# A change to a kernel

A Trainium2 kernel in Tile for eight cores. Each change is traced through the code before it is run; then its result is given, and at the end why.

## The inputs

From the reference program:

~~~python
D_MODEL = 1024
BATCH = 1
SEQ = 256
DEPTH = 2
CTX_LEN = 256
GRID_W = 64
N_MOD = 6
CONV_DIM = 512
CONV_K = 31
MLA_HEADS = 8
Q_LORA = 384
KV_LORA = 256
QK_NOPE = 64
QK_ROPE = 32
V_HEAD = 64
QK_HEAD = QK_NOPE + QK_ROPE
AXIS_PAIRS = QK_ROPE // 4
ROPE_THETA = 10000.0
SOFTMAX_SCALE = 1.0 / math.sqrt(QK_HEAD)
Q_BLOCK = 128
GMLP_DIM = 512
GMLP_GROUPS = 8
GMLP_GROUP_DIM = GMLP_DIM // GMLP_GROUPS
CHUNK = 128
N_BRANCH = 3
COL_Q = 2 * CONV_DIM
COL_KV = COL_Q + Q_LORA
COL_KR = COL_KV + KV_LORA
COL_GM = COL_KR + QK_ROPE
COL_GATE = COL_GM + 2 * GMLP_DIM
IN_DIM = COL_GATE + N_BRANCH * D_MODEL
D_FF = 2816
N_EXPERTS = 8
TOP_K = 2
D_FF_EXPERT = 3584
MOE_BLOCK = 128
N_DENSE_LAYERS = (DEPTH + 1) // 2
N_MOE_LAYERS = DEPTH // 2
RMS_EPS = 1e-6
LN_EPS = 1e-5
kernel_name = "hybrid_conv_mla_gmlp_moe_dit"
~~~

The reference program's inputs, by name, type and shape, before any split over the cores:

~~~text
x: bfloat16 [1, 256, 1024]
c: bfloat16 [1, 1024]
ctx: bfloat16 [1, 256, 1024]
c_ctx: bfloat16 [1024]
w_mod: bfloat16 [2, 1024, 6144]
b_mod: bfloat16 [2, 6144]
norm_g: bfloat16 [2, 4, 1024]
w_in: bfloat16 [2, 1024, 5792]
b_gate: bfloat16 [2, 3072]
conv_dw: bfloat16 [2, 31, 512]
conv_db: bfloat16 [2, 512]
conv_ln_g: bfloat16 [2, 512]
conv_ln_b: bfloat16 [2, 512]
w_conv_out: bfloat16 [2, 512, 1024]
q_norm_g: bfloat16 [2, 384]
w_uq: bfloat16 [2, 384, 768]
kv_norm_g: bfloat16 [2, 256]
w_ukv: bfloat16 [2, 256, 1024]
w_attn_out: bfloat16 [2, 512, 1024]
gmlp_ln_g: bfloat16 [2, 512]
gmlp_ln_b: bfloat16 [2, 512]
w_spatial: bfloat16 [2, 8, 128, 128]
b_spatial: bfloat16 [2, 8, 128]
w_gmlp_out: bfloat16 [2, 512, 1024]
w_out: bfloat16 [2, 1024, 1024]
ffn_w13: bfloat16 [1, 1024, 5632]
ffn_w2: bfloat16 [1, 2816, 1024]
router_w: bfloat16 [1, 1024, 8]
moe_w13: bfloat16 [1, 8, 1024, 7168]
moe_w2: bfloat16 [1, 8, 3584, 1024]
~~~

## The kernel

This version passes the check below. Parts that the changes do not touch are left out, as marked.

~~~python
import math
from contextlib import ExitStack
import numpy as np
import ml_dtypes
import concourse.bass as bass
from concourse import mybir
BF = mybir.dt.bfloat16
F32 = mybir.dt.float32
HF = mybir.dt.float16
AF = mybir.ActivationFunctionType
OP = mybir.AluOpType
AX = mybir.AxisListType
GROUPS = [list(range(8))]
ALL = ("core_a", "core_b", "hbm")
EPS_RMS = 1e-6
EPS_LN = 1e-5
SM_SCALE = 1.0 / math.sqrt(96.0)
def input_shard_spec():
    return {
        "x": (None, None, ALL),
        "ctx": (None, None, ALL),
        "norm_g": (None, None, ALL),
# ... lines 23 to 60 left out
def _slots():
    c = np.zeros((1, 264), np.float32)
    c[0, 0:256] = np.arange(256)
    c[0, 256:264] = np.arange(8)
    return c.astype(np.float16)
def _rope():
    t = np.arange(256)
    inv = (10000.0 ** (-np.arange(8, dtype=np.float32) / 8)).astype(np.float32)
    ang = np.stack([(t // 64).astype(np.float32)[:, None] * inv, (t % 64).astype(np.float32)[:, None] * inv])
    cs = np.zeros((128, 256), np.float32)
    for i in range(32):
        b, half, j = i // 16, (i % 16) // 8, i % 8
        cs[64 + i] = np.cos(ang[b, :, j])
        cs[96 + i] = np.sin(ang[b, :, j]) * (-1.0 if half == 0 else 1.0)
    return cs
class K:
    pass
def kernel(tc, ins, outs):
    nc = tc.nc
    V, S, G, T = nc.vector, nc.scalar, nc.gpsimd, nc.tensor
# ... lines 81 to 84 left out
    with tc.sbuf_pool(name="wp", bufs=1) as wp, tc.sbuf_pool(name="ap", bufs=1) as ap, \
# ... lines 86 to 89 left out
        def mm_tile():
            return pm.tile([128, 512], F32, name="mm", tag="mm")
        def sm_tile(shape=(128, 512), dt=F32):
            return psm.tile(list(shape), dt, name="smt", tag="smt")
        cst = wp.tile([128, 646], BF, name="cst")
        ident = cst[:, 0:128]
        nc.scalar.dma_start(out=cst[:], in_=consts_d[:, :])
        id16 = wp.tile([128, 128], HF, name="id16")
# ... lines 98 to 105 left out
        ET = mybir.EngineType
        crow = tp.tile([32, 128], BF, name="crow", tag="oT")
        nc.scalar.dma_start(out=crow[0:8, :], in_=ins["c"][0].rearrange("(k p) -> k p", p=128))
        nc.scalar.dma_start(out=crow[8:16, :], in_=ins["c_ctx"].rearrange("(k p) -> k p", p=128))
        x_sb = wp.tile([128, 4, 128], BF, name="x_sb")
# ... lines 111 to 113 left out
        L = [K(), K()]
        bulk = []
        def dep(inst, after):
            if after is not None:
                tc.add_manual_dep(inst.ins, after.ins.name, mybir.DependencyInfo(mybir.DependencyClass.Sync, mybir.DependencyReason.DATA), reason="pace")
        def big(out, in_, after=None, depth=4):
            d = nc.sync.dma_start(out=out, in_=in_)
            dep(d, after)
            if len(bulk) >= depth:
                dep(d, bulk[-depth])
            bulk.append(d)
            return d
        def load_mod(l, ms, after=None):
            k = L[l]
            if not hasattr(k, "wmod"):
                k.wmod = wq.tile([128, 8, 6, 128], BF, name="wmod", tag="wmod")
            src = ins["w_mod"][l].rearrange("(k p) (m n) -> p k m n", p=128, m=6)
            for m in ms:
                for q in range(2):
                    big(k.wmod[:, 4 * q:4 * q + 4, m, :], src[:, 4 * q:4 * q + 4, m, bass.ds(pid * 128, 128)], after)
        def load_small(l):
            k = L[l]
            v = wp.tile([48, 128], BF, name=f"vrow{l}")
# ... lines 137 to 149 left out
            k.gln = wp.tile([128, 2, 64], BF, name=f"gln{l}")
            q.dma_start(out=k.gln[:, 0, :], in_=ins["gmlp_ln_g"][l:l + 1, :].to_broadcast([128, 64]))
            q.dma_start(out=k.gln[:, 1, :], in_=ins["gmlp_ln_b"][l:l + 1, :].to_broadcast([128, 64]))
            k.bs = wp.tile([1, 128], BF, name=f"bs{l}")
            q.dma_start(out=k.bs[:], in_=ins["b_spatial"][l])
            k.ws = wp.tile([128, 128], BF, name=f"ws{l}")
            q.dma_start(out=k.ws[:], in_=ins["w_spatial"][l, 0])
        def cols_small(l):
            k = L[l]
            ps = psm.tile([128, 512], BF, name="smt", tag="smt")
            T.transpose(ps[:, 0:48], k.vrow[:], ident[0:48, 0:48])
            k.vc = wp.tile([128, 48], BF, name=f"vcol{l}")
            V.tensor_copy(k.vc[:], ps[:, 0:48])
            k.cvf = wp.tile([64, 3], F32, name=f"cvf{l}")
            V.tensor_copy(k.cvf[:], ps[0:64, 24:27])
            k.cvh = wp.tile([64, 2], F32, name=f"cvh{l}")
            V.tensor_scalar(k.cvh[:], ps[0:64, 25:27], 0.5, None, op0=OP.mult)
            V.tensor_scalar(k.vc[:, 0:16], ps[:, 0:16], 0.5, None, op0=OP.mult)
            k.gown = wp.tile([128, 1], F32, name=f"gown{l}")
            V.tensor_copy(k.gown[:], ps[:, 40:41])
            k.dwT, k.bmod, k.ng, k.bgate = k.vc[:, 0:16], k.vc[:, 27:33], k.vc[:, 33:37], k.vc[:, 37:40]
        def load_win(l, after=None, tiles=range(6)):
            k = L[l]
            if not hasattr(k, "win"):
                k.win = wq.tile([128, 8, 768], BF, name="win", tag="win")
                G.memset(k.win[:, :, 48:64], 0.0)
            src = ins["w_in"][l].rearrange("(k p) n -> p k n", p=128)
            w = k.win
            def ld(dst, off, n, dyn=True):
                big(w[:, :, dst:dst + n], src[:, :, bass.ds(pid * n + off, n)] if dyn else src[:, :, off:off + n], after)
            for t in tiles:
                if t == 0:
                    ld(0, 1024, 48)
                    ld(64, 1408, 32)
                    ld(96, 1664, 32, False)
                elif t == 1:
                    ld(128, 1696, 64)
                    ld(192, 2208, 64)
                elif t == 2:
                    ld(256, 0, 64)
                    ld(320, 512, 64)
                else:
                    for q in range(2):
                        big(w[:, 4 * q:4 * q + 4, 128 * t:128 * t + 128], src[:, 4 * q:4 * q + 4, bass.ds(pid * 128 + 2720 + 1024 * (t - 3), 128)], after)
        def load_mid(l, after=None):
            k = L[l]
            k.wuq = wp.tile([48, 8, 128], BF, name="wuq", tag="wuq")
            big(k.wuq[:, :, 0:96], ins["w_uq"][l].rearrange("(r p) n -> p r n", p=48), after)
            k.wukv = wp.tile([128, 8, 128], BF, name="wukv", tag="wukv")
            big(k.wukv[64:96], ins["w_ukv"][l].rearrange("(r p) n -> p r n", p=32), after)
            k.wcg = wp.tile([128, 8, 128], BF, name="wcg", tag="wcg")
            big(k.wcg[0:64], ins["w_conv_out"][l].rearrange("(r p) n -> p r n", p=64), after)
            big(k.wcg[64:128], ins["w_gmlp_out"][l].rearrange("(r p) n -> p r n", p=64), after)
            k.wao = wp.tile([64, 8, 128], BF, name="wao", tag="wao")
            big(k.wao[:], ins["w_attn_out"][l].rearrange("(r p) n -> p r n", p=64), after)
            k.wo = wp.tile([128, 8, 128], BF, name="wo", tag="wo")
            for q in range(2):
                big(k.wo[:, 4 * q:4 * q + 4], ins["w_out"][l].rearrange("(r p) n -> p r n", p=128)[:, 4 * q:4 * q + 4], after)
        def load_ffn(after=None):
            k = L[0]
            k.w13 = mo.tile([128, 8, 2, 352], BF, name="w13f", tag="mw13")
            src = ins["ffn_w13"][0].rearrange("(k p) (h n) -> p k h n", p=128, h=2)
            for h in range(2):
                for q in range(2):
                    big(k.w13[:, 4 * q:4 * q + 4, h, :], src[:, 4 * q:4 * q + 4, h, bass.ds(pid * 352, 352)], after)
            k.w2 = mo.tile([128, 3, 1024], BF, name="w2f", tag="mw2")
            big(k.w2[:, 0:2, :], ins["ffn_w2"][0, 0:256].rearrange("(t p) n -> p t n", p=128), after)
            big(k.w2[0:96, 2, :], ins["ffn_w2"][0, 256:352], after)
        moe_w13 = {}
        moe_w2 = {}
        w13src = ins["moe_w13"][0].rearrange("e (k p) (h n) -> e p k h n", p=128, h=2)
        def load_expert(e, after=None):
            t = mo.tile([128, 8, 2, 448], BF, name="mw13", tag="mw13")
            for h in range(2):
                for q in range(2):
                    big(t[:, 4 * q:4 * q + 4, h, :], w13src[e, :, 4 * q:4 * q + 4, h, bass.ds(pid * 448, 448)], after)
            moe_w13[e] = t
            t = mo.tile([128, 4, 1024], BF, name="mw2", tag="mw2")
            for q in range(2):
                big(t[0:112, 2 * q:2 * q + 2], ins["moe_w2"][0, e, 224 * q:224 * q + 224].rearrange("(t p) n -> p t n", p=112), after)
            moe_w2[e] = t
        def exchange(items, stream=None):
            with tc.collective(replica_groups=GROUPS, shared_outs=[o for o, _, _, _ in items], sems=len(items), stream=stream) as cc:
                incs = []
                for i, (o, s, kind, pat) in enumerate(items):
                    incs.append(cc.remote_dma_broadcast_einops(o, s, remote_sem=cc.sems[i], **{kind: pat}))
                for i, (o, s, kind, pat) in enumerate(items):
                    cc.wait_inc(cc.sems[i], incs[i], acquire=[o])
        csil = wp.tile([128, 8, 2], HF, name="csil")
        def mod_mm(l, ms):
            k = L[l]
            if not hasattr(k, "mod"):
                k.mod = wp.tile([128, 6, 2], F32, name=f"mod{l}")
            ps = sm_tile()
            for j, m in enumerate(ms):
                for kt in range(8):
                    T.matmul(ps[:, 2 * j:2 * j + 2], lhsT=k.wmod[:, kt, m, :], rhs=csil[:, kt, :], start=(kt == 0), stop=(kt == 7))
            m0, n = ms[0], len(ms)
            V.tensor_tensor(k.mod[:, m0:m0 + n, :], ps[:, 0:2 * n].rearrange("p (m s) -> p m s", s=2),
                            k.bmod[:, m0:m0 + n].unsqueeze(2).to_broadcast([128, n, 2]), OP.add)
        def sumsq_row(src, n, name, scale=1.0):
            sq = tp.tile([128, 512], BF, name="sq")
            S.activation(sq[:, 0:n], src, AF.Square, scale=scale)
            ps = sm_tile()
            T.matmul(ps[0:1, 0:n], lhsT=ones[:, 0:1], rhs=sq[:, 0:n], start=True, stop=True)
            row = tp.tile([1, 512], BF, name="ssrow")
            i = V.tensor_copy(row[:, 0:n], ps[0:1, 0:n])
            return row, i
        def ln_exp_table(after):
            dep(S.preload_act_table_set("natural_log_exp_and_others"), after)
        def rstd_bc(rows, n, dim, out, np_=128, lhs=None, k=8):
            ps = sm_tile()
            T.matmul(ps[0:np_, 0:n], lhsT=lhs if lhs is not None else ones[0:k, 0:np_], rhs=rows, start=True, stop=True)
            S.activation(out, ps[0:np_, 0:n], AF.Ln, bias=epsr[0:np_, :], scale=1.0 / dim)
            S.activation(out, out, AF.Exp, scale=-0.5)
        epsr = wp.tile([128, 1], F32, name="epsr")
        V.memset(epsr[:], EPS_RMS)
        epsl = wp.tile([128, 1], F32, name="epsl")
# ... lines 268 to 272 left out
        ptc = psm.tile([128, 512], BF, name="smt", tag="smt")
        T.transpose(ptc[:, 0:26], crow[0:26, :], ident[0:26, 0:26])
        vs0 = wp.tile([128, 10], BF, name="vs0")
# ... lines 276 to 278 left out
        h = wp.tile([128, 512], F32, name="h")
        pt = psm.tile([128, 512], BF, name="smt", tag="smt")
# ... lines 281 to 283 left out
        SEQS = ((0, 0, 256), (1, 256, 512))
        trig = []
        def pre_norm_send(l, which, n, name):
            k = L[l]
            A = wp.tile([128, 2], F32, name=f"A{l}{which}")
            msc = 1 if which == 0 else 4
            V.tensor_scalar(A[:], k.mod[:, msc, :], 1.0, None, op0=OP.add)
            V.tensor_tensor(A[:], A[:], k.ng[:, 2 * which:2 * which + 1].to_broadcast([128, 2]), OP.mult)
            hA = tp.tile([128, 512], HF, name="hA")
            for s, a, b in SEQS:
                if a < n:
                    V.tensor_scalar(hA[:, a:b], h[:, a:b], A[:, s:s + 1], None, op0=OP.mult)
            row, row_i = sumsq_row(h[:, 0:n], n, name)
            ln_exp_table(row_i)
            hall = ap.tile([128, 8, 512], HF, name="hall", tag="hall")
            rows = tp.tile([8, 512], BF, name="rows")
            exchange([(hall[:, :, 0:n], hA[:, 0:n], "repeat", "R p f -> S p R f"),
                      (rows[:, 0:n], row[:, 0:n], "repeat", "R s n -> S (R s) n")])
            rs = tp.tile([128, 512], F32, name="rs")
            rstd_bc(rows[:, 0:n], n, 1024, rs[:, 0:n])
            trig.append(row_i)
            return hall, rs
        def share_shift(specs, name):
            n = len(specs)
            src = wp.tile([128, n, 2], HF, name=f"shs{name}")
            for i, (l, m) in enumerate(specs):
                V.tensor_copy(src[:, i, :], L[l].mod[:, m, :])
            dst = wp.tile([128, 8, n * 2], HF, name=f"shd{name}")
            exchange([(dst[:], src[:].rearrange("p a b -> p (a b)"), "repeat", "R p f -> S p R f")], stream="sh")
            return dst
        def post_norm(l, ps, n, which):
            k = L[l]
            row, row_i = sumsq_row(ps[:, 0:n], n, "post", 0.5 if which == 0 else 1.0)
            ln_exp_table(row_i)
            rows = tp.tile([8, 512], BF, name="rows")
            exchange([(rows[:, 0:n], row[:, 0:n], "repeat", "R s n -> S (R s) n")])
            rs = tp.tile([128, 512], F32, name="rs")
            rstd_bc(rows[:, 0:n], n, 1024, rs[:, 0:n])
            Gt = wp.tile([128, 2], F32, name=f"G{l}{which}")
            V.tensor_tensor(Gt[:], k.mod[:, 2 if which == 0 else 5, :], k.ng[:, 2 * which + 1:2 * which + 2].to_broadcast([128, 2]), OP.mult)
            if which == 0:
                V.tensor_scalar(Gt[:], Gt[:], 0.5, None, op0=OP.mult)
            yn = tp.tile([128, 512], F32, name="yn", tag="tf", bufs=4)
            V.tensor_tensor(yn[:, 0:n], ps[:, 0:n], rs[:, 0:n], OP.mult)
            last = None
            for s, a, b in SEQS:
                if a < n:
                    last = V.scalar_tensor_tensor(h[:, a:b], yn[:, a:b], Gt[:, s:s + 1], h[:, a:b], OP.mult, OP.add)
            return last
        def prep(l):
            k = L[l]
            k.dg = wp.tile([128, 16, 64], BF, name="dg", tag="dg")
            (V if l == 0 else G).tensor_tensor(k.dg[:], I2.unsqueeze(1).to_broadcast([128, 16, 64]), k.dwT.unsqueeze(2).to_broadcast([128, 16, 64]), OP.mult)
            ps = psm.tile([128, 512], BF, name="smt", tag="smt")
            T.transpose(ps[:, 0:128], k.ws[:], ident)
            k.wsT = wp.tile([128, 128], BF, name=f"wsT{l}")
            V.tensor_copy(k.wsT[:], ps[:, 0:128])
        def swap_q(l):
            k = L[l]
            wv = k.wuq[:, :, 64:96].rearrange("p r (b h j) -> p r b h j", b=2, h=2)
            wsv = k.wuq[:, :, 96:128].rearrange("p r (b h j) -> p r b h j", b=2, h=2)
            for b in range(2):
                for hh in range(2):
                    G.tensor_copy(wsv[:, :, b, hh, :], wv[:, :, b, 1 - hh, :])
        def zbias(l, shd, idx, tiles, bias_name):
            ps = sm_tile()
            zb = wp.tile([128, len(tiles), 2], F32, name=bias_name)
            for j, (wf, M) in enumerate(tiles):
                for kt in range(8):
                    T.matmul(ps[0:M, 2 * j:2 * j + 2], lhsT=wf(kt), rhs=shd[:, kt, 2 * idx:2 * idx + 2], start=(kt == 0), stop=(kt == 7))
                V.tensor_copy(zb[0:M, j, :], ps[0:M, 2 * j:2 * j + 2])
            return zb
        def mixer(l, hall, rs, zb, nq, on_z, on_attn, on_wait):
# ... lines 357 to 360 left out
            def zmm(j, n):
                ps = mm_tile()
                for kt in range(8):
                    T.matmul(ps[:, 0:n], lhsT=k.win[:, kt, 128 * j:128 * j + 128], rhs=hall[:, kt, 0:n], start=(kt == 0), stop=(kt == 7))
                if l == 0:
                    pb = sm_tile()
                    for kt in range(8):
                        T.matmul(pb[:, 0:2], lhsT=k.win[:, kt, 128 * j:128 * j + 128], rhs=sh0[:, kt, 0:2], start=(kt == 0), stop=(kt == 7))
                    zt_ = wp.tile([128, 2], F32, name=f"zb0_{j}")
                    V.tensor_copy(zt_[:], pb[:, 0:2])
                    zbj[j] = zt_[:]
                return ps
            kT = tp.tile([96, 512], HF, name="kT")
            u_sb = tp.tile([64, 512], HF, name="u_sb")
            cvT = tp.tile([128, 512], HF, name="cvT")
            gates = tp.tile([128, 3, 512], HF, name="gates")
            gb = wp.tile([128, 3, 2], F32, name=f"gb{l}")
            def rope_to(dst, src_ps, n):
                t1 = tp.tile([128, 256], F32, name="rt1")
                t2 = tp.tile([128, 256], F32, name="rt2")
                V.tensor_tensor(t1[64:96], src_ps[64:96, 0:256], rope[64:96, :], OP.mult)
                V.tensor_tensor(t2[64:96], src_ps[96:128, 0:256], rope[96:128, :], OP.mult)
                V.tensor_tensor(dst[64:96, 0:256], t1[64:96], t2[64:96], OP.add)
                if n > 256:
                    S.copy(dst[64:96, 256:512], src_ps[64:96, 256:512])
            def gate_in(i):
                ps = zmm(3 + i, nq)
                V.tensor_tensor(gates[:, i, 0:nq], ps[:, 0:nq], rs[:, 0:nq], OP.mult)
                V.tensor_scalar(gb[:, i, :], zbj[3 + i], k.bgate[:, i:i + 1], 0.5, op0=OP.add, op1=OP.mult)
            ps = zmm(0, 512)
            zq = tp.tile([128, 512], F32, name="zq", tag="tf", bufs=4)
            zi = V.tensor_tensor(zq[:], ps[:], rs[:], OP.mult)
            cq = tp.tile([128, 512], HF, name="cq")
            sq = tp.tile([128, 512], BF, name="sq")
# ... lines 395 to 401 left out
            row2 = tp.tile([2, 512], HF, name="row2", tag="ssrow")
            V.tensor_scalar(row2[:], pr[0:2, :], 1.0 / 128, None, op0=OP.mult)
            cqa = ap.tile([128, 8, 512], HF, name="cqa", tag="xall")
            rows16 = tp.tile([16, 512], HF, name="rows16", tag="rows")
# ... lines 406 to 409 left out
            zc = tp.tile([128, 512], F32, name="zt", tag="tf", bufs=4)
            V.tensor_tensor(zc[:, 0:nq], p2[:, 0:nq], rs[:, 0:nq], OP.mult)
            hb2 = tp.tile([128, 2], F32, name="hb2")
            V.tensor_scalar(hb2[64:128], zbj[2][64:128, :], 0.5, None, op0=OP.mult)
            sg = tp.tile([64, 512], HF, name="sg")
            ust = tp.tile([128, 2, 272], HF, name="ust")
# ... lines 416 to 423 left out
            zt = tp.tile([128, 512], F32, name="zt", tag="tf", bufs=4)
# ... lines 425 to 438 left out
            sqc = tp.tile([128, 512], BF, name="sqc", tag="sq")
# ... lines 440 to 443 left out
            rkv = tp.tile([64, 512], F32, name="rkv", tag="tf", bufs=4)
# ... lines 445 to 449 left out
            rn = tp.tile([128, 4, 2], F32, name="rn")
# ... lines 451 to 462 left out
            st = tp.tile([128, 16], F32, name="st")
            V.tensor_copy(st[:, 0:ng], pst[:, 0:ng])
            sta = tp.tile([128, 8, 16], F32, name="sta")
            exchange([(sta[:, :, 0:ng], st[:, 0:ng], "repeat", "R p f -> S p R f")], stream="st")
            pn = psm.tile([128, 512], HF, name="smt", tag="smt")
            for t in range(nt):
                T.transpose(pn[:, t * 128:(t + 1) * 128], cvT[:, t * 128:(t + 1) * 128], id16[:])
            cvn = tp.tile([128, 512], HF, name="cvn")
# ... lines 471 to 479 left out
            rqs = tp.tile([128, 4], F32, name="rqs")
            V.tensor_scalar(rqs[:], rn[:, :, 0], SM_SCALE, None, op0=OP.mult)
            qT = tp.tile([96, 512], HF, name="qT")
# ... lines 483 to 490 left out
            vn = tp.tile([128, 4, 64], HF, name="vn")
            V.tensor_tensor(vn[:], pv[:, 0:256].rearrange("p (t c) -> p t c", c=64), rn[:, :, 1].unsqueeze(2).to_broadcast([128, 4, 64]), OP.mult)
            mv = tp.tile([128, 16], F32, name="mv")
# ... lines 494 to 496 left out
            var = tp.tile([128, 4, 2], F32, name="var")
# ... lines 498 to 501 left out
            nmr = tp.tile([128, 4, 1], F32, name="nmr")
            V.scalar_tensor_tensor(nmr[:, 0:nt], mvv[:, :, 0:1], -1.0, var[:, 0:nt, 0:1], OP.mult, OP.mult)
            cln = tp.tile([128, 512], HF, name="cln")
            pcv = psm.tile([128, 512], HF, name="smt", tag="smt")
# ... lines 506 to 513 left out
            vln = tp.tile([128, 4, 64], HF, name="vln")
# ... lines 515 to 520 left out
            hid = tp.tile([128, 512], HF, name="hid")
            hv = tp.tile([64, 512], HF, name="hv", tag="sg")
            S.activation(hid[0:64, 0:nq], pcv[0:64, 0:nq], AF.Tanh, bias=k.cvh[:, 1:2], scale=k.cvh[:, 0:1])
            def hid_out():
                V.tensor_scalar(hv[:, 0:nq], pcv[0:64, 0:nq], k.cvh[:, 0:1], k.cvh[:, 1:2], op0=OP.mult, op1=OP.add)
                V.tensor_tensor(hid[64:128, 0:nq], pg[0:64, 0:nq], u_sb[:, 0:nq], OP.mult)
                V.scalar_tensor_tensor(hid[0:64, 0:nq], hid[0:64, 0:nq], 1.0, hv[:, 0:nq], OP.add, OP.mult)
                hia = ap.tile([128, 8, 512], HF, name="hia", tag="hia")
                exchange([(hia[:, :, 0:nq], hid[:, 0:nq], "repeat", "R p f -> S p R f")])
                return hia
            po = mm_tile()
            def soft_a(i):
                s, a, t = units[i]
                nk = 512 if s == 0 else 256
                ti = a // 128 + t
                nm = tp.tile([128, 1], F32, name="nm", bufs=2)
                V.tensor_reduce(nm[:], scs[i][:, 0:nk], AX.X, OP.max, negate=True)
                nb = tp.tile([128, 1], F32, name="nb", bufs=2)
                V.tensor_tensor(nb[:], nm[:], rqs[:, ti:ti + 1], OP.mult)
                Pn[i] = tp.tile([128, 512], HF, name="P", bufs=2)
                sms[i] = tp.tile([128, 1], F32, name="ssum", bufs=2)
                S.activation(Pn[i][:, 0:nk], scs[i][:, 0:nk], AF.Exp, bias=nb[:], scale=rqs[:, ti:ti + 1], accum_out=sms[i][:])
            PTs = {}
            def soft_b(i):
                s, a, t = units[i]
                nk = 512 if s == 0 else 256
                if t == 0:
                    PTs[s] = tp.tile([128, 4, 256], HF, name="PT", bufs=2)
                V.reciprocal(sms[i][:], sms[i][:])
                dgn = tp.tile([128, 128], HF, name="dgn", bufs=2)
                V.tensor_scalar(dgn[:], id16[:], sms[i][:], None, op0=OP.mult)
                ppt = sm_tile()
                for kt in range(nk // 128):
                    T.matmul(ppt[:, kt * 128:(kt + 1) * 128], lhsT=Pn[i][:, kt * 128:(kt + 1) * 128], rhs=dgn[:], start=True, stop=True)
                V.tensor_copy(PTs[s][:, 0:nk // 128, t * 128:(t + 1) * 128], ppt[:, 0:nk].rearrange("p (k q) -> p k q", q=128))
            def pvmm(s, a, b):
                k0 = 0 if s == 0 else 256
                nkt = (512 - k0) // 128
                for kt in range(nkt):
                    T.matmul(po[0:64, a:b], lhsT=vn[:, k0 // 128 + kt, :], rhs=PTs[s][:, kt, :], start=(kt == 0), stop=(kt == nkt - 1))
# ... lines 561 to 570 left out
            oT = tp.tile([64, 512], HF, name="oT")
            V.tensor_copy(oT[:, 0:nq], po[0:64, 0:nq])
            oa = ap.tile([64, 8, 512], HF, name="oa", tag="xall")
# ... lines 574 to 585 left out
            y1 = tp.tile([128, 512], HF, name="y1")
            y2 = tp.tile([128, 512], HF, name="y2")
# ... lines 588 to 594 left out
            y3 = tp.tile([128, 512], HF, name="y2")
            V.scalar_tensor_tensor(y3[:, 0:nq], gates[:, 1, 0:nq], 1.0, pat[:, 0:nq], OP.add, OP.mult)
            V.tensor_tensor(y3[:, 0:nq], y3[:, 0:nq], y1[:, 0:nq], OP.add)
            ya = ap.tile([128, 8, 512], HF, name="ya", tag="hia")
# ... lines 599 to 602 left out
            return py
        def win_tiles(l):
            return [((lambda kt, j=j: L[l].win[:, kt, 128 * j:128 * j + 128]), 128) for j in range(6)]
        MAN = {ET.PE, ET.Activation, ET.DVE}
        mod_mm(0, [0, 1])
        sh0 = share_shift([(0, 0)], "a")
        hall, rs = pre_norm_send(0, 0, 512, "x0")
# ... lines 610 to 612 left out
        rope = wp.tile([128, 256], F32, name="rope")
# ... lines 614 to 618 left out
        prep(0)
        def attn0(i):
            mod_mm(0, [2, 3, 4, 5])
            cols_small(1)
            load_mod(1, [0, 1, 2, 3, 4, 5], i)
            load_win(1, i)
        def wait0():
            mod_mm(1, [0, 1, 2, 3, 4, 5])
        with tc.manual_schedule(engines=MAN):
            py = mixer(0, hall, rs, None, 512, lambda: None, attn0, wait0)
        sh1 = share_shift([(0, 3), (1, 0), (1, 3)], "b")
        post_norm(0, py, 512, 0)
        slc = wp.tile([128, 264], HF, name="slc")
        nc.scalar.dma_start(out=slc[:], in_=slots_d[0:1, :].to_broadcast([128, 264]))
        rw = wp.tile([128, 8], BF, name="rw")
        nc.scalar.dma_start(out=rw[:], in_=ins["router_w"][0])
        JT = [(0, 128), (128, 128), (256, 96)]
        ftiles = []
        for hh in range(2):
            for o, M in JT:
                ftiles.append(((lambda kt, hh=hh, o=o, M=M: L[0].w13[:, kt, hh, o:o + M]), M))
        zbf = zbias(0, sh1, 0, ftiles, "zbf")
        hall, rs = pre_norm_send(0, 1, 512, "f0")
        load_mid(1, trig[-1])
        prep(1)
        load_expert(0, trig[-1])
        Hs = tp.tile([128, 3, 512], HF, name="Hs", tag="gates")
        for j, (o, M) in enumerate(JT):
# ... lines 647 to 651 left out
            ta = tp.tile([128, 512], F32, name="zq", tag="tf", bufs=4)
            tg = tp.tile([128, 512], F32, name="zt", tag="tf", bufs=4)
            V.tensor_tensor(ta[0:M], pa[0:M, :], rs[0:M], OP.mult)
            V.tensor_tensor(tg[0:M], pgt[0:M, :], rs[0:M], OP.mult)
            sl = tp.tile([128, 512], HF, name="y1")
# ... lines 657 to 659 left out
        fsrc = ap.tile([128, 8, 512], HF, name="fsrc", tag="xall")
        for d in range(8):
            ps = mm_tile()
            for j, (o, M) in enumerate(JT):
                T.matmul(ps[:], lhsT=L[0].w2[0:M, j, d * 128:(d + 1) * 128], rhs=Hs[0:M, j, :], start=(j == 0), stop=(j == 2))
            if d % 2 == 0:
                S.copy(fsrc[:, d, :], ps[:])
            else:
                V.tensor_copy(fsrc[:, d, :], ps[:])
        def reduce_scatter(src, n):
            fr = ap.tile([128, 8, 512], HF, name="fr", tag="hia")
            exchange([(fr[:, :, 0:n], src[:, :, 0:n], "rearrange", "R p S f -> S p R f")])
            ps = mm_tile()
            for r in range(8):
                T.matmul(ps[:, 0:n], lhsT=id16[:], rhs=fr[:, r, 0:n], start=(r == 0), stop=(r == 7))
            return ps
        pf = reduce_scatter(fsrc, 512)
        post_norm(0, pf, 512, 1)
        zb1 = zbias(1, sh1, 1, win_tiles(1), "zb1")
        hall, rs = pre_norm_send(1, 0, 512, "x1")
        with tc.manual_schedule(engines=MAN):
            py = mixer(1, hall, rs, zb1, 256, lambda: load_expert(1, trig[-1]), lambda i: load_expert(2, i), lambda: None)
        post_norm(1, py, 256, 0)
        wq_cm.__exit__(None, None, None)
        mp = stack.enter_context(tc.sbuf_pool(name="mp", bufs=1))
        k = L[1]
        A = wp.tile([128, 1], F32, name="Af1")
        V.tensor_scalar(A[:], k.mod[:, 4, 0:1], 1.0, None, op0=OP.add)
        V.tensor_tensor(A[:], A[:], k.ng[:, 2:3], OP.mult)
        hA = tp.tile([128, 512], HF, name="hA")
        V.tensor_scalar(hA[:, 0:256], h[:, 0:256], A[:], None, op0=OP.mult)
        sq = tp.tile([128, 512], BF, name="sq")
        S.activation(sq[:, 0:256], h[:, 0:256], AF.Square)
        shr = wp.tile([128, 1], HF, name="shr")
# ... lines 694 to 699 left out
        rst = tp.tile([128, 26], F32, name="rst")
        rst_i = V.tensor_copy(rst[:], pst[:, 0:26])
        ln_exp_table(rst_i)
        rsa = tp.tile([128, 8, 26], F32, name="rsa", tag="sg")
        exchange([(rsa[:], rst[:], "repeat", "R p f -> S p R f")], stream="st")
        ptn = psm.tile([128, 512], HF, name="smt", tag="smt")
        for t in range(2):
            T.transpose(ptn[:, t * 128:(t + 1) * 128], hA[:, t * 128:(t + 1) * 128], id16[:])
        hns = tp.tile([128, 256], HF, name="hns", tag="cln")
        V.tensor_copy(hns[:], ptn[:, 0:256])
        hnf = ap.tile([128, 16, 256], HF, name="hnf", tag="hall")
        hn = hnf[:, 0:8, :]
        exchange([(hn, hns[:], "repeat", "R p f -> S p R f")])
        shf = wp.tile([128, 8], F32, name="shf")
        V.tensor_copy(shf[:], sh1[:, :, 4])
        iota = slc[:, 0:256]
        i8c = slc[:, 256:264]
        def b28(a):
            return a.unsqueeze(1).to_broadcast([128, 2, 8])
        def bl8(a):
            return a.unsqueeze(2).to_broadcast([128, 2, 8])
        red = wp.tile([128, 26], F32, name="red")
        V.tensor_reduce(red[:], rsa[:].rearrange("p r s -> p s r"), AX.X, OP.add)
        redt = red[:, 0:18].rearrange("p (t s) -> p t s", s=9)
        rsn = wp.tile([128, 2], F32, name="rsn")
        S.activation(rsn[:], redt[:, :, 8], AF.Ln, bias=epsr[:], scale=1.0 / 1024)
        S.activation(rsn[:], rsn[:], AF.Exp, scale=-0.5)
        lg = wp.tile([128, 2, 8], F32, name="lg")
        m8 = wp.tile([128, 2, 8], F32, name="m8")
        ix = wp.tile([128, 2, 8], mybir.dt.uint32, name="ix")
# ... lines 730 to 733 left out
        ixf = wp.tile([128, 2, 2], F32, name="ixf")
        V.tensor_copy(ixf[:], ix[:, :, 0:2])
        M1 = wp.tile([128, 2, 8], F32, name="M1")
        M2 = wp.tile([128, 2, 8], F32, name="M2")
        MM = wp.tile([128, 2, 8], BF, name="MM")
# ... lines 739 to 749 left out
        posm = wp.tile([128, 2, 8], F32, name="posm")
        V.scalar_tensor_tensor(posm[:], ppos, 1.0, MM[:], OP.add, OP.mult)
        V.tensor_scalar(posm[:], posm[:], -1.0, None, op0=OP.add)
        ci = wp.tile([1, 8], mybir.dt.int32, name="ci")
        cnt1 = wp.tile([1, 8], F32, name="cnt1")
        V.tensor_copy(cnt1[:], pp[0:1, 16:24])
        g1 = wp.tile([128, 2], F32, name="g1")
        g2 = wp.tile([128, 2], F32, name="g2")
# ... lines 758 to 762 left out
        gw = wp.tile([128, 2, 8], F32, name="gw")
# ... lines 764 to 766 left out
        hnat = wp.tile([128, 256], HF, name="hnat")
        gtb = wp.tile([128, 128], F32, name="gtb")
        def out_prep():
            hb = tp.tile([128, 256], HF, name="hb", tag="oT")
            V.tensor_copy(hb[:], h[:, 0:256])
            pout = psm.tile([128, 512], HF, name="smt", tag="smt")
            for t in range(2):
                T.transpose(pout[:, t * 128:(t + 1) * 128], hb[:, t * 128:(t + 1) * 128], id16[:])
            V.tensor_copy(hnat[:], pout[:, 0:256])
            Gt = wp.tile([128, 1], F32, name="Gtl")
            V.tensor_tensor(Gt[:], k.mod[:, 5, 0:1], k.ng[:, 3:4], OP.mult)
            dgt = wp.tile([128, 128], HF, name="dgt")
            V.tensor_scalar(dgt[:], id16[:], Gt[:], None, op0=OP.mult)
            pgb = sm_tile()
            T.matmul(pgb[:, 0:128], lhsT=ones, rhs=dgt[:], start=True, stop=True)
            V.tensor_copy(gtb[:], pgb[:, 0:128])
            V.tensor_copy(ci[:], cnt1[:])
        acc = [[mm_tile() for _ in range(2)] for _ in range(2)]
        def gather(e, b, Dp, xg):
            for t in range(2):
                V.tensor_scalar(Dp[:, t, :], iota[:, 128 * b:128 * b + 128], posm[:, t, e:e + 1], rsn[:, t:t + 1], op0=OP.is_equal, op1=OP.mult)
            for hf in range(2):
                px = sm_tile()
                for r in range(4):
                    for t in range(2):
                        T.matmul(px[:, r * 128:(r + 1) * 128], lhsT=hn[:, 4 * hf + r, t * 128:(t + 1) * 128], rhs=Dp[:, t, :], start=(t == 0), stop=(t == 1))
                V.tensor_tensor(xg[:, 4 * hf:4 * hf + 4, :], px[:].rearrange("p (k s) -> p k s", s=128),
                                shf[:, 4 * hf:4 * hf + 4].unsqueeze(2).to_broadcast([128, 4, 128]), OP.add)
        def spread(e, b, DG, ST, eng):
            for t in range(2):
                eng.tensor_scalar(DG[:, t, :], iota[:, 128 * b:128 * b + 128], posm[:, t, e:e + 1], gw[:, t, e:e + 1], op0=OP.is_equal, op1=OP.mult)
            pS = psm.tile([128, 512], HF, name="smt", tag="smt")
            for t in range(2):
                T.transpose(pS[:, t * 128:(t + 1) * 128], DG[:, t, :], id16[:])
            S.copy(ST[:], pS[:, 0:256])
        def up(e, xg, H):
            w13 = moe_w13[e]
            pa, pg = mm_tile(), mm_tile()
            for hh, p in ((0, pa), (1, pg)):
                for kt in range(8):
                    T.matmul(p[:, 0:448], lhsT=xg[:, kt, :], rhs=w13[:, kt, hh, :], start=(kt == 0), stop=(kt == 7))
            sl = mp.tile([128, 448], HF, name="sl2")
            S.activation(sl[:], pa[:, 0:448], AF.Silu)
            V.tensor_tensor(H[:], sl[:], pg[:, 0:448], OP.mult)
        def flip(H, HT):
            pT = psm.tile([128, 512], HF, name="smt", tag="smt")
            for j in range(4):
                T.transpose(pT[0:112, j * 128:(j + 1) * 128], H[:, j * 112:(j + 1) * 112], id16[:])
            V.tensor_copy(HT[0:112, :], pT[0:112, :])
        def down(e, HT, oe):
            w2 = moe_w2[e]
            for hf in range(2):
                po = mm_tile()
                for j in range(4):
                    T.matmul(po[:], lhsT=HT[0:112, j * 128:(j + 1) * 128], rhs=w2[0:112, j, hf * 512:(hf + 1) * 512], start=(j == 0), stop=(j == 3))
                if hf == 0:
                    S.copy(oe[:, 0:512], po[:])
                else:
                    V.tensor_copy(oe[:, 512:1024], po[:])
        def scatter(ST, oe, first, last):
            for t in range(2):
                for hf in range(2):
                    T.matmul(acc[t][hf][:], lhsT=ST[:, t * 128:(t + 1) * 128], rhs=oe[:, hf * 512:(hf + 1) * 512], start=first, stop=last, skip_group_check=True)
        def gather64(e, b, Dp, xg):
            for t in range(2):
                V.tensor_scalar(Dp[:, t, :], iota[:, 64 * b:64 * b + 64], posm[:, t, e:e + 1], rsn[:, t:t + 1], op0=OP.is_equal, op1=OP.mult)
            px = sm_tile()
            for r in range(8):
                for t in range(2):
                    T.matmul(px[:, r * 64:(r + 1) * 64], lhsT=hn[:, r, t * 128:(t + 1) * 128], rhs=Dp[:, t, :], start=(t == 0), stop=(t == 1))
            V.tensor_tensor(xg[:], px[:].rearrange("p (k s) -> p k s", s=64), shf[:].unsqueeze(2).to_broadcast([128, 8, 64]), OP.add)
        def spread64(e, b, DG, ST, eng):
            for t in range(2):
                eng.tensor_scalar(DG[:, t, :, :], iota[:, 64 * b:64 * b + 64].unsqueeze(1).to_broadcast([128, 2, 64]), posm[:, t, e:e + 1], gw[:, t, e:e + 1], op0=OP.is_equal, op1=OP.mult)
            pS = psm.tile([128, 512], HF, name="smt", tag="smt")
            for t in range(2):
                T.transpose(pS[:, t * 128:(t + 1) * 128], DG[:, t, :, :].rearrange("p a b -> p (a b)"), id16[:])
            S.copy(ST[:], pS[:, 0:256])
        def up64(e, xg, H):
            w13 = moe_w13[e]
            pag = mm_tile()
            for kt in range(8):
                for hh in range(2):
                    T.matmul(pag[64 * hh:64 * hh + 64, 0:448], lhsT=xg[:, kt, :], rhs=w13[:, kt, hh, :], start=(kt == 0), stop=(kt == 7), skip_group_check=True)
            sl = mp.tile([64, 448], HF, name="sl", bufs=2)
            S.activation(sl[:], pag[0:64, 0:448], AF.Silu)
            V.tensor_tensor(H[:], sl[:], pag[64:128, 0:448], OP.mult)
        def flip64(H, HT):
            pT = psm.tile([128, 512], HF, name="smt", tag="smt")
            for j in range(4):
                T.transpose(pT[0:112, j * 64:(j + 1) * 64], H[:, j * 112:(j + 1) * 112], id16[0:64, 0:64])
            V.tensor_copy(HT[0:112, :], pT[0:112, 0:256])
        def down64(e, HT, oe):
            w2 = moe_w2[e]
            po = mm_tile()
            for j in range(4):
                for hf in range(2):
                    T.matmul(po[64 * hf:64 * hf + 64, :], lhsT=HT[0:112, j * 64:(j + 1) * 64], rhs=w2[0:112, j, hf * 512:(hf + 1) * 512], start=(j == 0), stop=(j == 3), skip_group_check=True)
            S.copy(oe[:], po[:])
        def scatter64(ST, oe, first, last):
            for t in range(2):
                for hf in range(2):
                    T.matmul(acc[t][hf][:], lhsT=ST[64 * hf:64 * hf + 64, t * 128:(t + 1) * 128], rhs=oe[64 * hf:64 * hf + 64, :], start=first, stop=last, skip_group_check=True)
        xgs, Hs_, HTs, STs, oes = {}, {}, {}, {}, {}
        def do_gather(e):
            xgs[e] = mp.tile([128, 8, 64], HF, name="xg", bufs=2)
            gather64(e, 0, mp.tile([128, 2, 64], HF, name="Dp", bufs=2), xgs[e])
        def do_up(e):
            if e not in moe_w13:
                load_expert(e, rst_i)
            Hs_[e] = mp.tile([64, 448], HF, name="Hm", bufs=2)
            up64(e, xgs[e], Hs_[e])
        def do_flip(e):
            HTs[e] = mp.tile([128, 256], HF, name="HT", bufs=2)
            flip64(Hs_[e], HTs[e])
        def do_spread(e):
            STs[e] = mp.tile([128, 256], HF, name="ST", bufs=3)
            spread64(e, 0, mp.tile([128, 2, 2, 64], HF, name="DGp", bufs=2), STs[e], G)
        def do_down(e):
            oes[e] = mp.tile([128, 512], HF, name="oe", bufs=3)
            down64(e, HTs[e], oes[e])
        def overflow(e):
            with tc.If(cvals[e] > 64):
                xo = mp.tile([128, 8, 64], HF, name="xo")
                gather64(e, 1, mp.tile([128, 2, 64], HF, name="Do"), xo)
                Ho = mp.tile([64, 448], HF, name="Ho")
                up64(e, xo, Ho)
                So = mp.tile([128, 256], HF, name="So")
                spread64(e, 1, mp.tile([128, 2, 2, 64], HF, name="DGo"), So, V)
                HTo = mp.tile([128, 256], HF, name="HTo")
                flip64(Ho, HTo)
                oo = mp.tile([128, 512], HF, name="oo")
                down64(e, HTo, oo)
                scatter64(So, oo, False, False)
                with tc.If(cvals[e] > 128):
                    xo = tp.tile([128, 8, 128], HF, name="xo2", tag="PT", bufs=2)
                    gather(e, 1, tp.tile([128, 2, 128], HF, name="Do2", tag="qT"), xo)
                    Ho = tp.tile([128, 448], HF, name="Ho2", tag="u_sb")
                    up(e, xo, Ho)
                    So = tp.tile([128, 256], HF, name="So2", tag="oT")
                    spread(e, 1, tp.tile([128, 2, 128], HF, name="DGo2", tag="kT"), So, V)
                    HTo = tp.tile([128, 512], HF, name="HTo2", tag="cq")
                    flip(Ho, HTo)
                    oo = tp.tile([128, 1024], HF, name="oo2", tag="PT", bufs=2)
                    down(e, HTo, oo)
                    scatter(So, oo, False, False)
        with tc.manual_schedule(engines={ET.PE}):
            do_gather(0)
            for e in range(8):
# ... lines 916 to 919 left out
                if e == 0:
                    out_prep()
                    _, cvals = nc.values_load_multi_w_load_instructions(ci[0:1, 0:8], engines=[ET.PE, ET.Activation, ET.DVE], min_val=0, max_val=256)
                if e > 1:
                    scatter64(STs[e - 2], oes[e - 2], e == 2, False)
                if e > 0:
                    do_down(e - 1)
                do_flip(e)
                if e > 1:
                    overflow(e - 2)
            scatter64(STs[6], oes[6], False, False)
            overflow(6)
            do_down(7)
            overflow(7)
            scatter64(STs[7], oes[7], False, True)
        fs1 = ap.tile([128, 8, 2, 128], HF, name="fs1", tag="xall")
        for t in range(2):
            for hf in range(2):
                dst, src = fs1[:, 4 * hf:4 * hf + 4, t, :], acc[t][hf][:].rearrange("p (s d) -> p s d", d=128)
                if hf == 0:
                    S.copy(dst, src)
                else:
                    V.tensor_copy(dst, src)
        fr = ap.tile([128, 8, 256], HF, name="frm", tag="hia")
        exchange([(fr[:], fs1[:].rearrange("p s t d -> p s (t d)"), "rearrange", "R p S f -> S p R f")])
        py = mm_tile()
        for r in range(8):
            T.matmul(py[:, 0:256], lhsT=id16[:], rhs=fr[:, r, :], start=(r == 0), stop=(r == 7))
        ssn = wp.tile([128, 2], F32, name="ssn")
        sqj = tp.tile([128, 256], F32, name="sqj", tag="tf", bufs=4)
# ... lines 950 to 952 left out
        ssa = wp.tile([128, 8, 2], F32, name="ssa")
        exchange([(ssa[:], ssn[:], "repeat", "R p f -> S p R f")])
        yg = tp.tile([128, 2, 128], F32, name="yg", tag="tf", bufs=4)
        V.tensor_tensor(yg[:], py[:, 0:256].rearrange("p (t d) -> p t d", d=128), gtb[:].unsqueeze(1).to_broadcast([128, 2, 128]), OP.mult)
        rso = wp.tile([128, 2], F32, name="rso")
# ... lines 958 to 960 left out
        on = wp.tile([128, 2, 128], BF, name="on")
        for t in range(2):
            V.scalar_tensor_tensor(on[:, t, :], yg[:, t, :], rso[:, t:t + 1], hnat[:, t * 128:(t + 1) * 128], OP.mult, OP.add)
        oall = ap.tile([128, 2, 8, 128], BF, name="oall", tag="hall")
# ... lines 965 to 968 left out
~~~

## The check

Each version is built for the chip and then run in the instruction-level simulator with its race detector on. The run must end, and the outputs must be finite and agree with the reference within bounds. A version can fail by a data race, a semaphore race, a deadlock, NaN or inf, wrong values, a read of memory that it has not written, or a refusal by the build. The simulator fills memory that was never written with NaN and refuses most reads of bytes that still belong to an earlier tile. Tile gives a tile its slot at its first write; tiles of one tag take their slots in the order in which the code first writes them, while other ready work may be reordered; a deadlock over slots is found when the kernel is built.

## Change 1, to the kernel above

~~~diff
--- before.py
+++ after.py
@@ -311,12 +311,14 @@
             dst = wp.tile([128, 8, n * 2], HF, name=f"shd{name}")
             exchange([(dst[:], src[:].rearrange("p a b -> p (a b)"), "repeat", "R p f -> S p R f")], stream="sh")
             return dst
-        def post_norm(l, ps, n, which):
+        def post_norm(l, ps, n, which, hook=None):
             k = L[l]
             row, row_i = sumsq_row(ps[:, 0:n], n, "post", 0.5 if which == 0 else 1.0)
             ln_exp_table(row_i)
             rows = tp.tile([8, 512], BF, name="rows")
             exchange([(rows[:, 0:n], row[:, 0:n], "repeat", "R s n -> S (R s) n")])
+            if hook is not None:
+                hook()
             rs = tp.tile([128, 512], F32, name="rs")
             rstd_bc(rows[:, 0:n], n, 1024, rs[:, 0:n])
             Gt = wp.tile([128, 2], F32, name=f"G{l}{which}")
@@ -622,12 +624,15 @@
             cols_small(1)
             load_mod(1, [0, 1, 2, 3, 4, 5], i)
             load_win(1, i)
-        def wait0():
+        shl = []
+        def late_mod():
             mod_mm(1, [0, 1, 2, 3, 4, 5])
+            shl.append(share_shift([(1, 0), (1, 3)], "b"))
         with tc.manual_schedule(engines=MAN):
-            py = mixer(0, hall, rs, None, 512, lambda: None, attn0, wait0)
-        sh1 = share_shift([(0, 3), (1, 0), (1, 3)], "b")
-        post_norm(0, py, 512, 0)
+            py = mixer(0, hall, rs, None, 512, lambda: None, attn0, lambda: None)
+        sh1 = share_shift([(0, 3)], "c")
+        post_norm(0, py, 512, 0, late_mod)
+        shb = shl[0]
         slc = wp.tile([128, 264], HF, name="slc")
         nc.scalar.dma_start(out=slc[:], in_=slots_d[0:1, :].to_broadcast([128, 264]))
         rw = wp.tile([128, 8], BF, name="rw")
@@ -675,7 +680,7 @@
             return ps
         pf = reduce_scatter(fsrc, 512)
         post_norm(0, pf, 512, 1)
-        zb1 = zbias(1, sh1, 1, win_tiles(1), "zb1")
+        zb1 = zbias(1, shb, 0, win_tiles(1), "zb1")
         hall, rs = pre_norm_send(1, 0, 512, "x1")
         with tc.manual_schedule(engines=MAN):
             py = mixer(1, hall, rs, zb1, 256, lambda: load_expert(1, trig[-1]), lambda i: load_expert(2, i), lambda: None)
@@ -711,7 +716,7 @@
         hn = hnf[:, 0:8, :]
         exchange([(hn, hns[:], "repeat", "R p f -> S p R f")])
         shf = wp.tile([128, 8], F32, name="shf")
-        V.tensor_copy(shf[:], sh1[:, :, 4])
+        V.tensor_copy(shf[:], shb[:, :, 2])
         iota = slc[:, 0:256]
         i8c = slc[:, 256:264]
         def b28(a):
@@ -782,51 +787,6 @@
             V.tensor_copy(gtb[:], pgb[:, 0:128])
             V.tensor_copy(ci[:], cnt1[:])
         acc = [[mm_tile() for _ in range(2)] for _ in range(2)]
-        def gather(e, b, Dp, xg):
-            for t in range(2):
-                V.tensor_scalar(Dp[:, t, :], iota[:, 128 * b:128 * b + 128], posm[:, t, e:e + 1], rsn[:, t:t + 1], op0=OP.is_equal, op1=OP.mult)
-            for hf in range(2):
-                px = sm_tile()
-                for r in range(4):
-                    for t in range(2):
-                        T.matmul(px[:, r * 128:(r + 1) * 128], lhsT=hn[:, 4 * hf + r, t * 128:(t + 1) * 128], rhs=Dp[:, t, :], start=(t == 0), stop=(t == 1))
-                V.tensor_tensor(xg[:, 4 * hf:4 * hf + 4, :], px[:].rearrange("p (k s) -> p k s", s=128),
-                                shf[:, 4 * hf:4 * hf + 4].unsqueeze(2).to_broadcast([128, 4, 128]), OP.add)
-        def spread(e, b, DG, ST, eng):
-            for t in range(2):
-                eng.tensor_scalar(DG[:, t, :], iota[:, 128 * b:128 * b + 128], posm[:, t, e:e + 1], gw[:, t, e:e + 1], op0=OP.is_equal, op1=OP.mult)
-            pS = psm.tile([128, 512], HF, name="smt", tag="smt")
-            for t in range(2):
-                T.transpose(pS[:, t * 128:(t + 1) * 128], DG[:, t, :], id16[:])
-            S.copy(ST[:], pS[:, 0:256])
-        def up(e, xg, H):
-            w13 = moe_w13[e]
-            pa, pg = mm_tile(), mm_tile()
-            for hh, p in ((0, pa), (1, pg)):
-                for kt in range(8):
-                    T.matmul(p[:, 0:448], lhsT=xg[:, kt, :], rhs=w13[:, kt, hh, :], start=(kt == 0), stop=(kt == 7))
-            sl = mp.tile([128, 448], HF, name="sl2")
-            S.activation(sl[:], pa[:, 0:448], AF.Silu)
-            V.tensor_tensor(H[:], sl[:], pg[:, 0:448], OP.mult)
-        def flip(H, HT):
-            pT = psm.tile([128, 512], HF, name="smt", tag="smt")
-            for j in range(4):
-                T.transpose(pT[0:112, j * 128:(j + 1) * 128], H[:, j * 112:(j + 1) * 112], id16[:])
-            V.tensor_copy(HT[0:112, :], pT[0:112, :])
-        def down(e, HT, oe):
-            w2 = moe_w2[e]
-            for hf in range(2):
-                po = mm_tile()
-                for j in range(4):
-                    T.matmul(po[:], lhsT=HT[0:112, j * 128:(j + 1) * 128], rhs=w2[0:112, j, hf * 512:(hf + 1) * 512], start=(j == 0), stop=(j == 3))
-                if hf == 0:
-                    S.copy(oe[:, 0:512], po[:])
-                else:
-                    V.tensor_copy(oe[:, 512:1024], po[:])
-        def scatter(ST, oe, first, last):
-            for t in range(2):
-                for hf in range(2):
-                    T.matmul(acc[t][hf][:], lhsT=ST[:, t * 128:(t + 1) * 128], rhs=oe[:, hf * 512:(hf + 1) * 512], start=first, stop=last, skip_group_check=True)
         def gather64(e, b, Dp, xg):
             for t in range(2):
                 V.tensor_scalar(Dp[:, t, :], iota[:, 64 * b:64 * b + 64], posm[:, t, e:e + 1], rsn[:, t:t + 1], op0=OP.is_equal, op1=OP.mult)
@@ -885,31 +845,21 @@
         def do_down(e):
             oes[e] = mp.tile([128, 512], HF, name="oe", bufs=3)
             down64(e, HTs[e], oes[e])
-        def overflow(e):
-            with tc.If(cvals[e] > 64):
+        def overflow(e, b=1):
+            with tc.If(cvals[e] > 64 * b):
                 xo = mp.tile([128, 8, 64], HF, name="xo")
-                gather64(e, 1, mp.tile([128, 2, 64], HF, name="Do"), xo)
+                gather64(e, b, mp.tile([128, 2, 64], HF, name="Do"), xo)
                 Ho = mp.tile([64, 448], HF, name="Ho")
                 up64(e, xo, Ho)
                 So = mp.tile([128, 256], HF, name="So")
-                spread64(e, 1, mp.tile([128, 2, 2, 64], HF, name="DGo"), So, V)
+                spread64(e, b, mp.tile([128, 2, 2, 64], HF, name="DGo"), So, V)
                 HTo = mp.tile([128, 256], HF, name="HTo")
                 flip64(Ho, HTo)
                 oo = mp.tile([128, 512], HF, name="oo")
                 down64(e, HTo, oo)
                 scatter64(So, oo, False, False)
-                with tc.If(cvals[e] > 128):
-                    xo = tp.tile([128, 8, 128], HF, name="xo2", tag="PT", bufs=2)
-                    gather(e, 1, tp.tile([128, 2, 128], HF, name="Do2", tag="qT"), xo)
-                    Ho = tp.tile([128, 448], HF, name="Ho2", tag="u_sb")
-                    up(e, xo, Ho)
-                    So = tp.tile([128, 256], HF, name="So2", tag="oT")
-                    spread(e, 1, tp.tile([128, 2, 128], HF, name="DGo2", tag="kT"), So, V)
-                    HTo = tp.tile([128, 512], HF, name="HTo2", tag="cq")
-                    flip(Ho, HTo)
-                    oo = tp.tile([128, 1024], HF, name="oo2", tag="PT", bufs=2)
-                    down(e, HTo, oo)
-                    scatter(So, oo, False, False)
+                if b < 3:
+                    overflow(e, b + 1)
         with tc.manual_schedule(engines={ET.PE}):
             do_gather(0)
             for e in range(8):
@@ -925,11 +875,10 @@
                 if e > 0:
                     do_down(e - 1)
                 do_flip(e)
-                if e > 1:
-                    overflow(e - 2)
+                if e > 0:
+                    overflow(e - 1)
+            do_down(7)
             scatter64(STs[6], oes[6], False, False)
-            overflow(6)
-            do_down(7)
             overflow(7)
             scatter64(STs[7], oes[7], False, True)
         fs1 = ap.tile([128, 8, 2, 128], HF, name="fs1", tag="xall")
~~~

### Trace

1. Hunks in diff order.
 - `post_norm` gains `hook`, called after the row exchange and before `rs`.
 - `wait0` becomes `late_mod`: `mod_mm(1, ...)` plus `share_shift([(1, 0), (1, 3)], "b")`. Layer 0's own shift goes out as `share_shift([(0, 3)], "c")`. Tags touched: smt, shsb/shdb, shsc/shdc, stream "sh".
 - `zbias(1, ...)` reads `shb` index 0; `shf` reads `shb[:, :, 2]`.
 - The 128-slot helpers (`gather`, `spread`, `up`, `flip`, `down`, `scatter`) go.
 - `overflow` becomes recursive over b = 1, 2, 3.
 - The expert loop calls `overflow(e - 1)` instead of `overflow(e - 2)`; the tail puts `do_down(7)` first. PSUM touched: `acc`, four mm banks.

2. Hook: are the operands of `mod_mm(1, ...)` written by then? `attn0` runs inside the mixer and calls `cols_small(1)` (writes `k.vc`, hence `k.bmod`) and `load_mod(1, [0..5], i)` (writes `k.wmod`). The hook runs after the mixer, so both writers precede it. `mod_mm(0, [2, 3, 4, 5])` comes before `load_mod(1)`, so the old weights have been read before the tag is reused. `post_norm(0, ...)` itself reads `L[0].mod` columns 2 and 5, not layer 1's. Closed.

3. PSUM slots in the hook: `sumsq_row` takes one smt tile and frees it after `V.tensor_copy(row...)`. `mod_mm` takes one and frees it after its `V.tensor_tensor`. `rstd_bc` takes one later. `py` sits in tag mm, so nothing in smt is held across the hook. One smt slot at a time suffices, and no cycle forms.

4. Shift indices. `dst` is [128, 8, 2n]. For "b", n = 2: columns 0:2 hold (1,0), 2:4 hold (1,3). `zbias(1, shb, 0, ...)` reads `shd[:, kt, 0:2]`, which is (1,0). `shf` reads column 2, which is (1,3) for s = 0; formerly column 4 of a six-wide tile. For "c", n = 1: `zbias(0, sh1, 0, ...)` reads 0:2, which is (0,3). All three in range and right. `shl` is filled before `shb = shl[0]`, because `post_norm` calls the hook synchronously.

5. Stream order. The "sh" collectives are issued "a", "c", "b" on every core, with the post exchange between "c" and "b" on the default stream. Each has its own destination tile and `cc.sems`, with a `cc.wait_inc` acquiring it. Every core traces the same program, so no core waits for an exchange that another lacks. Closed by `cc.wait_inc(cc.sems[i], incs[i], acquire=[o])`.

6. Recursion. b = 1: `cvals > 64`, slots 64..127. b = 2: `> 128`, 128..191. b = 3: `> 192`, 192..255. `iota[:, 64 * b:64 * b + 64]` ends at 256, within `slc[:, 0:256]`. At b = 3 `if b < 3` stops. Before the change the second level covered `128 * 1 .. 255` in one block, so coverage is equal. Tags xo, Ho, So, HTo, oo have one slot each; at level b the last readers (`up64`, `flip64`, `down64`, `scatter64`) are all traced before the nested call, so no tile is needed past its successor's first write. `spread64` uses V with fp16 SBUF output, legal as at b = 1. The removed helpers have no remaining printed caller.

7. Expert weights. `overflow(e - 1)` at trip e reads `moe_w13[e - 1]` and `moe_w2[e - 1]`, a shorter life than `overflow(e - 2)` needed. `cvals` is loaded at e = 0; the first use is now at e = 1. `ci` is copied in `out_prep`, before the load. Closed.

8. Loop order on `acc`, by hand.
 - e = 0: no down, no scatter, no overflow.
 - e = 1: `if e > 1` false, so no `scatter64`; `do_down(0)`; `do_flip(1)`; then `overflow(0)`.
 - e = 2: `scatter64(STs[0], oes[0], e == 2, False)`, with `first` True; then `do_down(1)`, `do_flip(2)`, `overflow(1)`.
 - e = 7: scatter 5, down 6, flip 7, `overflow(6)`.
 - Tail: down 7, scatter 6, overflow 7, scatter 7 with `last`.
 Question: can `overflow(0)` write `acc` before the group is opened? Its body ends in `scatter64(So, oo, False, False)`, that is start=False into the four `acc` banks. The opening matmul with start=True comes a full trip later, at e == 2.

9. Does anything keep that early partial sum? The Trainium skill's page on PSUM states that a first_mm matmul clears the written bits of the bank over the quadrants written and overwrites its output. `scatter64` at e = 2 covers all 128 partitions and 512 columns of each bank with hf 0 and 1. So the addend of `overflow(0)` is overwritten, whatever stale values it was added to. `manual_schedule(engines={ET.PE})` holds PE to the written order, and the same page says PSUM writes land in issue order. In the old loop `overflow(0)` followed scatter 0 in trip e = 2, so the sum survived. Nothing adds expert 0's slots 64 and up again: `do_spread` and `do_gather` use b = 0. Lines 916 to 919 are left out; the `e == 2` flag on the printed scatter still marks the opening.

10. Effect. Tokens in expert 0's slots from 64 on lose that expert's weighted output. This requires `cvals[0] > 64`. 256 tokens with top 2 over 8 experts average exactly 64 per expert, so the branch is plausible but its taking is not printed. If taken, `acc` also gets its first write there, with start=False onto banks of earlier mm tiles; the written bits there come from earlier matmuls. A simulator that counts this accumulate as a read of another tile's bytes would stop earlier; otherwise finite values result.

11. Other experts. `overflow(1)` at e = 2 follows the opening scatter of expert 0, so it accumulates properly though it precedes scatter 1. Overflow 2 to 7 likewise; `overflow(7)` precedes the `last` scatter. ST and oe with bufs=3: at trip e, `do_down(e - 1)` follows the scatter of e - 2, so at most two are live. In the tail 6 and 7 are live.

12. Weighing. The hook, indices, streams and recursion close. The one fault is `overflow(0)` before start=True: certain in order, conditional on expert 0 holding more than 64 tokens. When taken, contributions vanish and the outputs stay finite but wrong for those tokens; a refused stale read is a smaller possibility. If expert 0 holds at most 64, nothing else found would fail it. The forecast is wrong values, with a considerable chance of a pass through an untaken branch.

Verdict before the run: it gives wrong values (chance of passing: 39 in 100).

### Result

The version read memory that it had not written, or went out of bounds.

~~~text
concourse.bass_interp.WorkerFailure: Worker process crashed during simulation: 1 (exit code 1), 2 (exit code 1), 3 (exit code 1), 4 (exit code 1), 5 (exit code 1), 6 (exit code 1), 7 (exit code 1), 8 (exit code 1)
Worker 1 raised RuntimeError: Attempt to read data for psum tensor mm_1815 (id: 106) accessed memory that's potentially conflicting with
- mm_1696 (line 91, id: 100)
(The other workers' errors are in this exception's `raised`, and on stderr.)
~~~

## Trying a fix

Steps 8 and 10 found this: `overflow(0)` at e = 1 accumulates into unopened `acc`. mm_1815 (id 106) is likely an `acc` bank; its bytes still belong to mm_1696 (id 100), allocated at `mm_tile`'s line 91. The repair must put `overflow(0)` after trip 2's opening scatter.

~~~diff
--- before.py
+++ after.py
@@ -876,5 +876,7 @@
                     do_down(e - 1)
                 do_flip(e)
-                if e > 0:
+                if e == 2:
+                    overflow(0)
+                if e > 1:
                     overflow(e - 1)
             do_down(7)
~~~

At e = 2 `scatter64` opens all four `acc` banks before `overflow(0)`, and every later overflow follows too. Each expert keeps one overflow call. Expert 0's weights live as long as in the passing version, so slots should suffice. What remains is what the stop hid: recursive overflow reusing one-slot tags inside nested branches, two overflow blocks in one trip, or a late race. The build already accepted the recursion, so passing is likely. Chance of passing: 84 in 100.

The patched version passed the check.

The run confirms that opening `acc` before `overflow(0)` suffices; the patched version was not run on a chip. The patch cures the fault. It gives up the change's earlier slot for expert 0 alone: its overflow is back in trip 2. "The repair must put `overflow(0)` after trip 2's opening scatter" is too strong: the opening scatter could instead move to trip 1, between `do_down(0)` and `overflow(0)`, if the left-out lines 916 to 919 write `STs[0]` by then; it must then not run again in trip 2.

## Why change 1 failed

A matmul with start=False adds to what its bank holds where the written bits are set, so there it reads the bank; the check refuses such a read of bytes that still belong to an earlier tile. Before the change, `overflow(e - 2)` under `if e > 1` put `overflow(0)` behind the opening scatter of trip 2, so `acc` took its slots with start=True.

A chip would be harmed when the branch is taken (not run): by the Trainium skill's PSUM page, the accumulate adds to stale data where bits are set, and the later first_mm matmul overwrites the result, so expert 0's slots from 64 on are lost.

The trace in hindsight. Steps 8 and 9 found the fault. Step 12 ranked its outcome wrongly. Step 10 had the deciding event, `acc` getting "its first write there, with start=False onto banks of earlier mm tiles", but step 12 called the refused read "a smaller possibility". That was left unchecked against the stated check. The refused read at e = 1 precedes the overwriting at e = 2, so it is met before any output can be compared.

Step 8's "Its body ends in" is loose: the nested `overflow(e, b + 1)` follows that scatter. Step 11's "at most two are live" is not shown for ST, because no call of `do_spread` is printed (lines 916 to 919 are left out). No second fault was named, and the patched version, which changes only where `overflow(0)` is called, showed none.

To carry over. When a change moves accumulating matmuls to an earlier trip, find the start=True matmul of that bank and check that it still comes first. If it does not, and where the start=False matmul writes the bytes still belong to an earlier tile and the written bits are set, expect, with `skip_group_check=True` as on `acc` here, the refused read of that tile's bytes before any wrong value.
